# A change to a kernel

A Trainium2 kernel in Tile. Each change is traced through the code before it is run; then its result is given, and at the end why.

## The inputs

From the reference program:

~~~python
D_MODEL = 1024
BATCH = 1
SEQ = 2048
DEPTH = 1
HEAD_DIM = 64
RWKV_HEADS = 4
RWKV_N = 64
RWKV_W = RWKV_HEADS * RWKV_N
RWKV_DECAY_RANK = 64
RWKV_AAA_RANK = 64
RWKV_GATE_RANK = 128
RWKV_LN_EPS = 64e-5
MLSTM_HEADS = 4
MLSTM_DV = 64
MLSTM_DK = 32
MLSTM_W = MLSTM_HEADS * MLSTM_DV
MLSTM_CONV = 4
MLSTM_CHUNK = 64
GATE_SOFTCAP = 15.0
SWA_Q_HEADS = 4
SWA_KV_HEADS = 2
SWA_WINDOW = 128
SWA_W = SWA_Q_HEADS * HEAD_DIM
SWA_KV_W = SWA_KV_HEADS * HEAD_DIM
FOX_HEADS = 4
FOX_W = FOX_HEADS * HEAD_DIM
ATTN_BLOCK = 128
REL_BUCKETS = 32
REL_MAX_DIST = 128
D_FF = 2816
FFN_CONV = 3
NORM_EPS = 1e-6
RWKV_SPLITS = (RWKV_W, RWKV_W, RWKV_W, RWKV_DECAY_RANK, RWKV_AAA_RANK, RWKV_GATE_RANK)
MLSTM_SPLITS = (2 * MLSTM_HEADS * MLSTM_DK, MLSTM_W, MLSTM_W, MLSTM_HEADS, MLSTM_HEADS)
SWA_SPLITS = (SWA_W, SWA_KV_W, SWA_KV_W)
FOX_SPLITS = (FOX_W, FOX_W, FOX_W, FOX_HEADS)
GROUP_SPLITS = (sum(RWKV_SPLITS), sum(MLSTM_SPLITS), sum(SWA_SPLITS), sum(FOX_SPLITS))
~~~

The reference program's inputs, by name, type and shape:

~~~text
x: float32 [1, 2048, 1024]
w_in: float32 [1, 1024, 3084]
w_out: float32 [1, 1024, 1024]
norm_mix_pre: float32 [1, 1024]
norm_mix_post: float32 [1, 1024]
norm_ffn_pre: float32 [1, 1024]
norm_ffn_post: float32 [1, 1024]
rwkv_mu: float32 [1, 1024]
rwkv_w0: float32 [1, 256]
rwkv_w_up: float32 [1, 64, 256]
rwkv_a0: float32 [1, 256]
rwkv_a_up: float32 [1, 64, 256]
rwkv_g_up: float32 [1, 128, 256]
rwkv_k_k: float32 [1, 256]
rwkv_k_a: float32 [1, 256]
rwkv_r_k: float32 [1, 4, 64]
rwkv_ln_w: float32 [1, 256]
rwkv_ln_b: float32 [1, 256]
mlstm_conv_w: float32 [1, 4, 256]
mlstm_conv_b: float32 [1, 256]
mlstm_b_i: float32 [1, 4]
mlstm_b_f: float32 [1, 4]
mlstm_norm: float32 [1, 256]
swa_sinks: float32 [1, 4]
fox_b_f: float32 [1, 4]
rel_bias: float32 [32, 4]
ffn_w_up: float32 [1, 1024, 5632]
ffn_conv_w: float32 [1, 3, 2816]
ffn_conv_b: float32 [1, 2816]
ffn_w_down: float32 [1, 2816, 1024]
~~~

## The kernel

This version passes the check below. Parts that the changes do not touch are left out, as marked.

~~~python
import math
from contextlib import ExitStack
import numpy as np
import concourse.bass as bass
import concourse.tile as tile
from concourse import mybir
F32 = mybir.dt.float32
F16 = mybir.dt.float16
BF16 = mybir.dt.bfloat16
F32R = mybir.dt.float32r
I32 = mybir.dt.int32
AF = mybir.ActivationFunctionType
# ... lines 13 to 17 left out
T, D, P, C, KT = 2048, 1024, 128, 512, 8
NC = T // C
NSUB = C // P
DFF, NF = 2816, 22
W = 256
# ... lines 23 to 118 left out
class Trunk:
# ... lines 120 to 123 left out
    def pool(self, ctx, name, bufs=1, space=None, side=None):
        kw = {} if space is None else {"space": space}
        if side is not None:
# ... lines 127 to 130 left out
    def setup(self):
# ... lines 132 to 163 left out
        by = lambda p, n: [[d.tile([p, C], F32, name=f"{n}{h}{c}") for c in range(NC)] for h in range(4)]
# ... lines 165 to 192 left out
    def split_w(self, pool, tag, srcs, n, ug, bufs=None):
        nc = self.nc
        kw = {} if bufs is None else {"bufs": bufs}
# ... lines 196 to 208 left out
        if ug is None:
# ... lines 210 to 241 left out
    def split_t(self, x, sc, h, out):
        nc = self.nc
        if sc is None:
# ... lines 245 to 251 left out
    def norm_u(self, pool, x, n, grow, U, i, h=None, bufs=1):
        nc = self.nc
        if h is None:
# ... lines 255 to 278 left out
    def stage1(self):
# ... lines 280 to 283 left out
        U = self.U = [up.tile([P, 2, KT, C], F16, name=f"U{c}") for c in range(NC)]
# ... lines 285 to 287 left out
        with ExitStack() as cx:
# ... lines 289 to 296 left out
            def unorm(c):
                self.small = sx
                for i in range(NSUB):
                    x, h = None, None
                    if c < NC - 1:
                        slot = lambda n, k: U[n].rearrange("p s k c -> p (s k c)")[:, k * 2 * D:(k + 1) * 2 * D]
                        x, h = (slot(3, i), slot(2, i)) if c < NC - 2 else (slot(3, i % 2), slot(3, 2 + i % 2))
# ... lines 304 to 313 left out
            for c in range(NC):
                if c < NC - 1:
# ... lines 316 to 321 left out
                if c == NC - 1:
# ... lines 323 to 364 left out
    def rwkv_mix(self, c, j, w, cy):
# ... lines 366 to 369 left out
        if self.carry is None:
# ... lines 371 to 393 left out
    def rwkv_unit(self, c, hp, half):
# ... lines 395 to 584 left out
        if self.ST[hp] is None:
# ... lines 586 to 619 left out
    def fillers(self, ctx):
# ... lines 621 to 629 left out
        def cm(j, fn, cs=range(NC), w=None):
# ... lines 631 to 636 left out
        def tm(srcs, n, fn, cs=range(NC), w=None):
            w = w or self.split_w(fb, "fv", srcs, n * KT, self.ug[:, 0:1], bufs=1)
            for c in cs:
                for i2 in range(2):
# ... lines 641 to 644 left out
                    t0 = c * NSUB + 2 * i2
# ... lines 646 to 649 left out
        def plain(dst, mul):
            def f(c, cs, ps, un):
                z = zs()
                if mul is None:
# ... lines 654 to 702 left out
            return f
        def vparts(dst, sc, pv, n, rs, un):
            z = fp.tile([P, 2, n // 64, 2, 64], F16, name="zp", tag="zs", bufs=4)
            v = pv[:, :, 0:n].rearrange("p i (h d) -> p i h d", d=64)
            for i in range(2):
                nc.scalar.activation(out=z[:, i, :, 0], in_=v[:, i], func=AF.Copy, scale=2.0 ** -20)
                nc.vector.scalar_tensor_tensor(out=z[:, i, :, 1], in0=v[:, i], scalar=2.0 ** -20, in1=z[:, i, :, 0], op0=ALU.mult, op1=ALU.subtract)
            nc.vector.tensor_scalar(out=sc, in0=un, scalar1=2.0 ** 20, scalar2=None, op0=ALU.mult)
            nc.sync.dma_start(out=rows(dst, rs), in_=z.rearrange("p i h n d -> p i (h n d)"))
        def vf(t0, rs, pv, un):
            vparts(self.vF, self.vsc[:, 1:2], pv, 256, rs, un)
        def vg(t0, rs, pv, un):
            vparts(self.vS, self.vsc[:, 0:1], pv, P, rs, un)
            nc.vector.scalar_tensor_tensor(out=self.gt12[:, t0:t0 + 2], in0=pv[:, :, P:P + 12], scalar=un, in1=self.pr["b12"].unsqueeze(1).to_broadcast([P, 2, 12]),
                                           op0=ALU.mult, op1=ALU.add)
        def vm(t0, rs, pv, un):
            for i in range(2):
                z = fp.tile([P, 324], F32, name="vm", tag="zs", bufs=4)
                z65 = z[:, 0:260].rearrange("p (h d) -> p h d", d=65)
                nc.gpsimd.memset(z65[:, :, 64:65], 1.0)
                nc.gpsimd.memset(z[:, 260:324], 0.0)
                nc.scalar.activation(out=z65[:, :, 0:64], in_=pv[:, i].rearrange("p (h d) -> p h d", h=4), func=AF.Copy, scale=un)
                nc.sync.dma_start(out=self.vM[(t0 + i) * P:(t0 + i + 1) * P], in_=z)
        def om(t0, rs, pv, un):
            nu = self.small.tile([P, 1], F32, name="nu")
            nc.vector.tensor_scalar(out=nu, in0=un, scalar1=-1.0, scalar2=None, op0=ALU.mult)
            z = zs()
            nc.scalar.activation(out=z, in_=pv.rearrange("p i n -> p (i n)"), func=AF.Exp, scale=nu)
            self.sigm(z)
            zv = z.rearrange("p (i n) -> p i n", i=2)
            nc.gpsimd.tensor_tensor(out=zv, in0=zv, in1=mnorm.unsqueeze(1).to_broadcast([P, 2, 256]), op=ALU.mult)
            nc.sync.dma_start(out=rows(self.oM, rs), in_=zv)
        A = self.A
        two = lambda a: [x for x in a.rearrange("p (a b) -> a p b", a=2)]
        pieces = lambda a, m: [a[:, i * (a.shape[1] // m):(i + 1) * (a.shape[1] // m)] for i in range(m)]
        tm(pieces(A["w_vg"], 2), 140, vg)
        sf = self.small
        self.gates(cm_)
        self.small = sf
        for n in range(3):
            cm(10 + n, plain(self.zS[n], 0.125 if n < 2 else None))
        with ExitStack() as cs:
            self.swa_setup(cs)
            for c in range(NC):
                self.swa_chunk(c)
            self.small = sf
            tm(pieces(A["w_tm"][0], 2), 256, vm)
            cm(8, conv(0))
            tm(pieces(A["w_tm"][1], 2), 256, om)
            cm(9, conv(1))
            self.o_weights(fb)
        self.mlstm_setup(cm_)
        self.mlstm()
        self.small = sf
        tm(pieces(A["w_tm"][2], 2), 256, vf)
        self.cm_ = cm_
        def heads(n):
            self.small = sf
            cm(15 + n, fk(n))
            cm(13 + n, fq(n))
        heads(0)
        self.fill_heads = heads
    def stage2(self):
        with ExitStack() as co:
            self.cr_.close()
            keep = self.pool(self.ctx, "keep_n")
            self.sn = self.pool(self.ctx, "small_n", bufs=4)
            with ExitStack() as ck:
                self.fk = self.pool(ck, "fk")
                items = [(h, c) for c, hs in ((0, (0, 1)), (1, (0, 1)), (0, (2, 3)), (1, (2, 3)), (2, range(4)), (3, range(4))) for h in hs]
                self.fox_pools(ck, 6, 4, 6)
                self.fox_setup()
                self.fox_items = iter(items)
                self.fox(3, True)
                self.fill_heads(1)
                self.twice = False
                self.cm_.close()
                self.cf.close()
                self.cu.close()
                self.psfs.append(self.pool(ck, "ps_a1", bufs=2, space=PSUM))
# ... lines 783 to 794 stand in the diff
            self.sd = keep.tile([P, 2], F32, name="sd")
            self.sf = keep.tile([P, NC, 2], F32, name="sf")
            u2b = self.pool(self.cb, "u2b")
# ... lines 798 to 804 stand in the diff
        e = pool.tile(list(x.shape), F32, name=name + "e")
        nc.vector.scalar_tensor_tensor(out=e, in0=x, scalar=-1.0, in1=x, op0=ALU.mult, op1=ALU.min)
        nc.scalar.activation(out=e, in_=e, func=AF.Exp)
        nc.scalar.activation(out=e, in_=e, func=AF.Ln, bias=1.0)
        ll = pool.tile(list(x.shape), F32, name=name)
        nc.vector.scalar_tensor_tensor(out=ll, in0=x, scalar=0.0, in1=e, op0=ALU.min, op1=ALU.subtract)
        return ll
    def gates_f(self, kp, psp):
        nc = self.nc
        N = 64
        cst = kp.tile([N, P + 64], F32, name="fcst")
        lo, _ = _COFF["ltri"]
        nc.sync.dma_start(out=cst[:, P:], in_=self.A["cst"][0:N, _CGR["G"][0] + lo:_CGR["G"][0] + lo + 64])
        nc.vector.memset(cst[:, 0:P], 1.0)
        lx = self.logsig(kp, self.gt12[:, :, 8:12], "lx")
        L = kp.tile([P, 4, 16], F32, name="fL")
        nc.vector.tensor_copy(out=L, in_=lx.rearrange("p i h -> p h i"))
        ps = psp.tile([P, C], F32, name="psf", tag="psx")
        nc.tensor.transpose(ps[0:N, 0:P], L.rearrange("p h i -> p (h i)"), self.ident)
        x = kp.tile([N, 2, P], F32, name="fx")
        nc.vector.tensor_copy(out=x[:, 0], in_=ps[0:N, 0:P])
        nc.vector.tensor_tensor_scan(x[:, 1], cst[:, 0:P], x[:, 0], 0.0, ALU.mult, ALU.add)
        xb = x[:, 1]
        ps = psp.tile([P, C], F32, name="psf", tag="psx")
        nc.tensor.matmul(ps[0:N, 0:1], lhsT=cst[:, P:], rhs=xb[:, P - 1:P], start=True, stop=True)
        mp = kp.tile([N, 1], F32, name="fmp")
        nc.vector.tensor_copy(out=mp, in_=ps[0:N, 0:1])
        nc.vector.tensor_scalar(out=xb, in0=xb, scalar1=mp, scalar2=None, op0=ALU.add)
        xh = kp.tile([N, 2, P], F32R, name="fxh")
        nc.vector.tensor_copy(out=xh[:, 0], in_=xb)
        nc.vector.tensor_tensor(out=xh[:, 1], in0=xb, in1=xh[:, 0].bitcast(F32), op=ALU.subtract)
        mo = kp.tile([2, C], F32, name="mone")
        nc.vector.memset(mo, -1.0)
        for h in range(4):
            for c in range(NC):
                nc.scalar.dma_start(out=self.kB[h][c][64:66], in_=mo)
        for n in range(2):
            for h in range(4):
                for c in range(NC):
                    i = 16 * h + NSUB * c
                    nc.sync.dma_start(out=self.kB[h][c][66 + n].rearrange("(i t) -> i t", t=P), in_=xh[i:i + NSUB, n].bitcast(F32))
    def gates_m(self, kp, tp, psp):
        nc = self.nc
        self.consts(kp, "M")
        self.consts(tp, "G")
        g = self.gt12
        N = 64
        e = tp.tile([P, 16, 8], F32, name="ge")
        nc.scalar.activation(out=e, in_=g[:, :, 0:8], func=AF.Exp, scale=2.0 / 15.0)
        nc.vector.tensor_scalar(out=e, in0=e, scalar1=1.0, scalar2=None, op0=ALU.add)
        nc.vector.reciprocal(out=e, in_=e)
        nc.vector.tensor_scalar(out=e, in0=e, scalar1=-30.0, scalar2=15.0, op0=ALU.mult, op1=ALU.add)
        lf = self.logsig(tp, e[:, :, 4:8], "lf")
        L3 = tp.tile([P, 2, 4, 16], F32, name="L3")
        for n, s in enumerate((e[:, :, 0:4], lf)):
            nc.vector.tensor_copy(out=L3[:, n], in_=s.rearrange("p i h -> p h i"))
        ps = psp.tile([P, C], F32, name="psm", tag="psx")
        for n in range(2):
            nc.tensor.transpose(ps[0:N, n * P:(n + 1) * P], L3[:, n].rearrange("p h i -> p (h i)"), self.ident)
        LG = tp.tile([N, 2, P], F32, name="LG")
        nc.scalar.copy(out=LG.rearrange("p n t -> p (n t)"), in_=ps[0:N, 0:2 * P])
        one = tp.tile([N, P], F32, name="one")
        nc.vector.memset(one, 1.0)
        LI, LF = LG[:, 0], LG[:, 1]
        b = tp.tile([N, P], F32, name="gb")
        nc.vector.tensor_tensor_scan(b, one, LF, 0.0, ALU.mult, ALU.add)
        m = tp.tile([N, P], F32, name="gmx")
        nc.vector.tensor_tensor_scan(m, LF, LI, NEG, ALU.add, ALU.max)
        ps = psp.tile([P, C], F32, name="psm", tag="psx")
        nc.tensor.transpose(ps[0:1, 0:N], b[:, P - 1:P], self.ident[0:N, 0:N])
        nc.tensor.transpose(ps[0:1, N:2 * N], m[:, P - 1:P], self.ident[0:N, 0:N])
        r = tp.tile([1, 4, N], F32, name="gr")
        nc.vector.tensor_copy(out=r[:, 0:2].rearrange("p a n -> p (a n)"), in_=ps[0:1, 0:2 * N])
        for h in range(4):
            sl = slice(16 * h, 16 * h + 16)
            nc.vector.tensor_tensor_scan(r[:, 2, sl], r[:, 0, sl], r[:, 1, sl], 0.0, ALU.add, ALU.max)
        nc.vector.memset(r[:, 3], 0.0)
        h16 = lambda t: t.rearrange("p (h i) -> p h i", h=4)
        nc.vector.tensor_copy(out=h16(r[:, 3])[:, :, 1:16], in_=h16(r[:, 2])[:, :, 0:15])
        ps = psp.tile([P, C], F32, name="psm", tag="psx")
# ... lines 885 to 930 left out
    def mlstm(self):
        f = self.mlstm_front(0)
        for t in range(NC * NSUB):
            g = self.mlstm_front(t + 1) if t + 1 < NC * NSUB else None
# ... lines 935 to 1023 left out
    def swa_chunk(self, c):
        nc, wk, pss, small = self.nc, self.sw, self.psx, self.ss
        def front(i):
            t = c * NSUB + i
# ... lines 1028 to 1076 left out
        def back(i, PT, sm, sv):
# ... lines 1078 to 1089 left out
            t = c * NSUB + i
            nc.sync.dma_start(out=self.y[t * P:(t + 1) * P, 512:768], in_=yo.rearrange("p h d -> p (h d)"))
        f = front(0)
        for i in range(NSUB):
            g = front(i + 1) if i + 1 < NSUB else None
# ... lines 1095 to 1102 left out
    def fox_setup(self):
# ... lines 1104 to 1112 left out
        self.V2 = self.fk.tile([P, NC * NSUB, 4, 129], F16, name="FV")
        nc.gpsimd.memset(self.V2[:, :, :, 128:129], 1.0)
        for c in range(NC):
            cs, ts = slice(c * C, (c + 1) * C), slice(c * NSUB, (c + 1) * NSUB)
            for h in range(4):
                nc.scalar.dma_start(out=self.V2[:, ts, h, 0:128], in_=self.vF[cs, h * P:(h + 1) * P].rearrange("(i p) d -> p i d", p=P))
# ... lines 1119 to 1141 left out
    def fox_front(self, hp, c):
        nc, small = self.nc, self.sf
        qa, qb, K = self.ops = self.fox_load(hp, c)
        mx = small.tile([P, NSUB, 4], F32, name="fmx", bufs=3)
        for i in range(NSUB):
            isl = slice(i * P, (i + 1) * P)
            for b in range(c + 1):
# ... lines 1149 to 1155 left out
                if b < c or i < NSUB - 1:
                    yield
        mr = small.tile([P, 2, NSUB], F32R, name="fmr", bufs=3)
        if c > 0:
            mn = small.tile([P, NSUB], F32, name="fmn", bufs=3)
# ... lines 1161 to 1166 left out
        for i in range(NSUB):
            nc.tensor.matmul(ps[64:66, i * P:(i + 1) * P], lhsT=mr[:, :, i].bitcast(F32), rhs=self.ident, start=True, stop=True)
        nc.scalar.copy(out=qb[64:66], in_=ps[64:66])
        yield
    def fox_back(self, hp, c, ops):
        nc, wk, small = self.nc, self.fw, self.sf
        qa, qb, K = ops
        po = [self.pso.tile([P, C], F32, name="pso") for n in range(2)]
        hs = {}
        ns, lag = 4 * (c + 1), 2
        def num(s):
            b, ks = s // NSUB, slice(s % NSUB * P, s % NSUB * P + P)
            o = max(0, s - 4 * c) * P
            ps = self.fox_bank()
            nc.tensor.matmul(ps[:, o:], lhsT=K[b][0][:, ks], rhs=qa[:, o:], start=True, stop=False)
            nc.tensor.matmul(ps[:, o:], lhsT=K[b][1][:, ks], rhs=qb[:, o:], start=False, stop=b < c)
            if b == c:
                nc.tensor.matmul(ps[:, o:o + P], lhsT=self.fmask[:, 0], rhs=self.fmask[:, 1], start=False, stop=True)
            e = wk.tile([P, C], F32, name="fP", bufs=self.fbufs[1])
            nc.scalar.activation(out=e[:, o:], in_=ps[:, o:], func=AF.Exp, scale=-1.0, bias=self.ln2k)
            h = hs[s] = wk.tile([P, 2, C], F16, name="fhl", bufs=self.fbufs[2])
            nc.scalar.copy(out=h[:, 0, o:], in_=e[:, o:])
            eng = nc.gpsimd if s % 3 == 1 else nc.vector
            eng.tensor_tensor(out=h[:, 1, o:], in0=e[:, o:], in1=h[:, 0, o:], op=ALU.subtract)
        def pv(s):
            h = hs.pop(s)
            for i in range(max(0, s - 4 * c), NSUB):
                for n in range(2):
                    nc.tensor.matmul(po[i // 2][:, i % 2 * 129:i % 2 * 129 + 129], lhsT=h[:, n, i * P:(i + 1) * P], rhs=self.V2[:, s, hp],
                                     start=s == 0 and n == 0 and i % 2 == 0, stop=s == 4 * c + i and n == 1 and i % 2 == 1)
            for m in range(2):
                if s == 4 * c + 2 * m + 1:
                    out(m)
        def out(m):
            v = po[m][:, 0:258].rearrange("p (i d) -> p i d", i=2)
            rd = small.tile([P, 2], F32, name="frd", bufs=4)
            nc.vector.reciprocal(out=rd.unsqueeze(2), in_=v[:, :, 128:129])
            nc.vector.tensor_scalar(out=rd, in0=rd, scalar1=self.vsc[:, 1:2], scalar2=None, op0=ALU.mult)
            yo = wk.tile([P, 2, 64], F32, name="yfox", bufs=4)
            nc.scalar.copy(out=yo, in_=v[:, :, 0:64])
            nc.vector.tensor_tensor(out=yo, in0=v[:, :, 64:128], in1=yo, op=ALU.add)
            nc.vector.tensor_tensor(out=yo, in0=yo, in1=rd.unsqueeze(2).to_broadcast([P, 2, 64]), op=ALU.mult)
            r = c * C + m * W
            self.mark = nc.scalar.dma_start(out=self.y[r:r + W, 768 + hp * 64:768 + hp * 64 + 64].rearrange("(i p) d -> p i d", p=P), in_=yo)
        for s in range(ns + lag):
            if s < ns:
                num(s)
            if s >= lag:
                pv(s - lag)
            yield
    def fox(self, n, first=False):
        if first:
            self.item = next(self.fox_items)
            for _ in self.fox_front(*self.item):
                pass
        for _ in range(n):
            it, self.item = self.item, next(self.fox_items, None)
            back = self.fox_back(*it, self.ops)
            front, due = None, 0.0
            if self.item is not None:
                front, ratio = self.fox_front(*self.item), (self.item[1] + 1) / (it[1] + 0.75)
            for _ in back:
                due += ratio if front is not None else 0.0
                while front is not None and due >= 1.0:
                    due -= 1.0
                    if next(front, self) is self:
                        front = None
            for _ in front or ():
                pass
    def o_setup(self, ctx):
        nc = self.nc
        self.U2 = [self.u2p.tile([P, 2, KT, C], F16, name=f"V{c}") for c in range(NC - 1)] + [None]
        self.so = self.small = self.pool(ctx, "small_o", bufs=2, side="right")
        wp = self.pool(ctx, "wo", side="right")
        self.pso2 = self.pool(ctx, "ps_g", bufs=2, space=PSUM, side="right")
        self.row(wp, "post1")
        self.grow2 = self.gain_row(wp, 1)
        self.Wo = []
        for n in range(2):
            t = wp.tile([P, 2, KT, C], F16, name=f"Wo{n}")
            with self.tc.issue_after(self.mark.ins):
                for k in range(KT):
# ... lines 1249 to 1258 stand in the diff
        for n in range(2):
            a = self.A["w_o"][n].rearrange("p (a b) -> a p b", a=8)
            m = self.small.tile([P, 9], F32, name="wm9")
            for i in range(8):
                st = sp.tile([P, C], F32, name="wso")
                nc.sync.dma_start(out=st, in_=a[i])
                nc.vector.tensor_reduce(out=m[:, i:i + 1], in_=st, axis=AX.X, op=ALU.max, apply_absolute_value=True)
            nc.vector.tensor_reduce(out=m[:, 8:9], in_=m[:, 0:8], axis=AX.X, op=ALU.max)
            mm = self.small.tile([P, 1], F32, name="wmm")
            nc.gpsimd.partition_all_reduce(mm, m[:, 8:9], P, RMAX)
            un, sc = self.pow2(mm, 14)
            nc.vector.tensor_copy(out=self.uo[:, n:n + 1], in_=un)
            nc.vector.tensor_copy(out=self.uo[:, 2 + n:3 + n], in_=sc)
            for i in range(8):
                st = sp.tile([P, C], F32, name="wso")
                nc.sync.dma_start(out=st, in_=a[i])
                h = sp.tile([P, 2, C], F16, name="hl_wo")
                nc.scalar.activation(out=h[:, 0], in_=st, func=AF.Copy, scale=self.uo[:, 2 + n:3 + n])
                nc.vector.scalar_tensor_tensor(out=h[:, 1], in0=st, scalar=self.uo[:, 2 + n:3 + n], in1=h[:, 0], op0=ALU.mult, op1=ALU.subtract)
                nc.sync.dma_start(out=self.wO[n, :, :, i], in_=h)
    def o_front(self, t):
        nc, wk, small = self.nc, self.ow, self.so
        self.small = small
        y = wk.tile([P, D], F32, name="y", bufs=2)
        nc.sync.dma_start(out=y, in_=self.y[t * P:(t + 1) * P])
        m = small.tile([P, 1], F32, name="ym")
        nc.vector.tensor_reduce(out=m, in_=y, axis=AX.X, op=ALU.max, apply_absolute_value=True)
        un, sc = self.pow2(m, 14)
        yt = wk.tile([P, 2, KT, P], F16, name="yt", bufs=2)
        self.split_t(y, sc, wk.tile([P, 2, D], F16, name="hl", tag="hl", bufs=2), yt)
        t1 = small.tile([P, 4], F32, name="ot1", bufs=3)
        for n in range(2):
            nc.vector.tensor_tensor(out=t1[:, n:n + 1], in0=self.Wo[n][2], in1=un, op=ALU.mult)
        return yt, t1
    def o_back(self, t, f, nt):
        nc, wk, small = self.nc, self.ow, self.so
        yt, t1 = f
        r = slice(t * P, (t + 1) * P)
        x = wk.tile([P, D], F32, name="xr")
        nc.scalar.dma_start(out=x, in_=self.A["x"][r])
        o = wk.tile([P, D], F32, name="o", bufs=1)
        ss = small.tile([P, 3], F32, name="oss")
        for n in range(2):
            ns = slice(n * C, (n + 1) * C)
            ps = self.pso2.tile([P, C], F32, name="psg2")
            for m in range(0, C, 256):
                self.gemm_tm(ps[:, m:m + 256], (yt[:, 0], yt[:, 1]), slice(0, P), self.Wo[n], m, 256)
            nc.scalar.activation(out=o[:, ns], in_=ps, func=AF.Copy, scale=t1[:, n:n + 1])
            nc.scalar.activation(out=ps, in_=o[:, ns], func=AF.Square, accum_out=ss[:, n:n + 1])
        nxt = None if nt is None else self.o_front(nt)
        nc.vector.tensor_tensor(out=ss[:, 2:3], in0=ss[:, 0:1], in1=ss[:, 1:2], op=ALU.add)
        self.rsqrt(t1[:, 2:3], ss[:, 2:3], 1.0 / D, EPS)
        nc.vector.scalar_tensor_tensor(out=o, in0=o, scalar=t1[:, 2:3], in1=self.pr["post1"], op0=ALU.mult, op1=ALU.mult)
        nc.gpsimd.tensor_tensor(out=x, in0=x, in1=o, op=ALU.add)
        nc.scalar.dma_start(out=self.x2[r], in_=x)
        self.norm_u(wk, x, 1, self.grow2, self.U2[t // NSUB], t % NSUB, bufs=2)
        return nxt
    def combine(self, p, buf, T):
        nc = self.nc
        B = [self.U2[2 * p + c][:, :, 4 * k:4 * k + 4] for c in range(2) for k in range(2)]
        for k in range(4):
            for t in range(0, C, W):
                ts = slice(t, t + W)
                x = buf(2 * k + t // W)
                for n, o in enumerate((0, 2, 1, 3)):
                    nc.gpsimd.tensor_tensor(out=x[:, o], in0=B[n][:, 0, k, ts], in1=B[n][:, 1, k, ts], op=ALU.add)
                for o, a, b in ((0, 1, 0), (1, 3, 1), (3, 3, 0), (2, 2, 3)):
                    nc.vector.tensor_tensor(out=x[:, o], in0=x[:, a], in1=x[:, b], op=ALU.subtract)
                nc.scalar.copy(out=T[:, :, 0, k, ts], in_=x)
                nc.vector.tensor_tensor(out=T[:, :, 1, k, ts], in0=x, in1=T[:, :, 0, k, ts], op=ALU.subtract)
    def stage_n(self):
        nc = self.nc
        self.fD = self.dram.tile([NF, P, T], F32, name="fD")
        with ExitStack() as ctx:
            self.small = self.sn
            self.raw = self.pool(ctx, "raw_n", bufs=1)
            self.wp = self.pool(ctx, "w_n", bufs=2)
            self.wk = self.pool(ctx, "wk_n", bufs=2)
            self.psw = self.pool(ctx, "ps_w", bufs=2, space=PSUM)
            tp = self.pool(ctx, "t1_n", side="right")
            W = {}
# ... lines 1340 to 1380 left out
    def up_split(self, w, mark):
# ... lines 1382 to 1384 left out
        with ExitStack() as c:
            if mark is not None:
# ... lines 1387 to 1389 left out
        W = self.wp.tile([P, 2, 7, C], F16, name="Wup")
# ... lines 1391 to 1461 left out
    def ffn_down(self):
        nc = self.nc
        with ExitStack() as ctx:
# ... lines 1465 to 1475 left out
            def weights(j):
                r = early[0] if j < 3 else st.tile([P, D], F32, name="wdr", bufs=3)
                nc.scalar.dma_start(out=r, in_=self.A["w_dn"][j])
                W = Wd[j]
# ... lines 1480 to 1493 left out
            def out(c, i, ps):
# ... lines 1495 to 1506 left out
                (nc.vector if c == NC - 1 and i == NSUB - 1 else nc.gpsimd).tensor_tensor(out=x, in0=x, in1=o, op=ALU.add)
                nc.sync.dma_start(out=self.out[r], in_=x)
            bank = lambda: ps_.tile([P, C], F32, name="psd")
            ps = [[bank() for n in range(2)] for i in range(NSUB)]
            for j in range(NF):
# ... lines 1512 to 1515 left out
                for i in range(NSUB):
# ... lines 1517 to 1520 left out
            for c in range(1, NC):
                F = [values(c, j) for j in range(NF)]
                for i in range(NSUB):
# ... lines 1524 to 1549 left out
~~~

## The check

Each version is built for the chip and then run in the instruction-level simulator with its race detector on. The run must end, and the outputs must be finite and agree with the reference within bounds. A version can fail by a data race, a semaphore race, a deadlock, NaN or inf, wrong values, a read of memory that it has not written, or a refusal by the build. The simulator fills memory that was never written with NaN and refuses most reads of bytes that still belong to an earlier tile. Tile gives a tile its slot at its first write; tiles of one tag take their slots in the order in which the code first writes them, while other ready work may be reordered; a deadlock over slots is found when the kernel is built.

## Change 1, to the kernel above

~~~diff
--- before.py
+++ after.py
@@ -783,12 +783,9 @@
                 self.u2p = self.pool(self.c2, "u2", side="right")
                 self.o_setup(co)
                 self.fox(3)
-                self.o_tiles(0)
-                self.fox(2)
-                self.o_tiles(1)
-                self.fox(4)
-                self.o_tiles(2)
-                self.fox(4)
+                for n, t in ((1, ((0,),)), (1, ((1,),)), (1, ((2,), 2)), (1, ((3, 4),)), (1, ((5,),)), (1, ((6,),)), (1, ((7,), 7)), (1, ((8, 9),)), (1, ((10,), 10)), (1, ((),))):
+                    self.o_tiles(*t)
+                    self.fox(n)
             self.row(keep, "post2")
             self.mF = keep.tile([P, NC, NF], F32, name="mF")
             self.mD = keep.tile([P, NF], F32, name="mD")
@@ -798,7 +795,7 @@
             self.U2[NC - 1] = u2b.tile([P, 2, KT, C], F16, name="V3")
             self.Tc = [u2b.tile([P, 4, 2, 4, C], F16, name="T0")]
             self.tails = {}
-            self.o_tiles(NC - 1)
+            self.o_tiles(range(11, 16), 15)
             self.combine(0, lambda n: self.ow.tile([P, 4, W], F32, name="xs"), self.Tc[0])
     def logsig(self, pool, x, name):
         nc = self.nc
@@ -1249,10 +1246,12 @@
                     nc.sync.dma_start(out=t[:, :, k], in_=self.wO[n, :, :, k])
             self.Wo.append((t[:, 0], t[:, 1], self.uo[:, n:n + 1]))
         self.ow = self.pool(ctx, "ow", bufs=1, side="right")
-    def o_tiles(self, c):
-        of = self.o_front(c * NSUB)
-        for t in range(c * NSUB, (c + 1) * NSUB):
-            of = self.o_back(t, of, t + 1 if t + 1 < (c + 1) * NSUB else None)
+        self.of = None
+    def o_tiles(self, ts, last=None):
+        for t in ts:
+            if self.of is None:
+                self.of = self.o_front(t)
+            self.of = self.o_back(t, self.of, t + 1 if t != last else None)
     def o_weights(self, sp):
         nc = self.nc
         self.wO = self.dram.tile([2, P, 2, KT, C], F16, name="wO")
~~~

### Trace

1. The hunks in order.
 - Hunk 1 (`stage2`): three whole-chunk `o_tiles` calls and `fox(2)`, `fox(4)`, `fox(4)` become ten pairs of `self.o_tiles(*t)` and `self.fox(n)`. It touches the `y` rows, the `ow` and `small_o` tags, the `ps_g` banks and `self.U2`.
 - Hunk 2: `self.o_tiles(NC - 1)` becomes `self.o_tiles(range(11, 16), 15)`.
 - Hunk 3 (`o_setup`, `o_tiles`): `self.of = None` is added, and `o_tiles` takes a sequence and a `last`, with the prefetch kept in `self.of` between calls.

2. How do the tuples unpack? `(1, ((0,),))` gives `n=1` and `t=((0,),)`, so the call is `o_tiles((0,))`. `(1, ((2,), 2))` gives `o_tiles((2,), 2)`. `(1, ((3, 4),))` gives `o_tiles((3, 4))`. `(1, ((),))` gives `o_tiles(())`, whose loop body never runs. The types are right. `n` and `t` are new locals of `stage2`. The later printed `lambda n:` binds its own `n`, so nothing printed there reads either.

3. Fox count. `items` holds, as (head, chunk): 0 (0,0), 1 (1,0), 2 (0,1), 3 (1,1), 4 (2,0), 5 (3,0), 6 (2,1), 7 (3,1), 8 to 11 chunk 2, 12 to 15 chunk 3. `fox(3, True)` and `fox(3)` run items 0 to 5, and the ten `fox(1)` run 6 to 15. The total is 16, as before (3+3+2+4+4). On the last, `next(self.fox_items, None)` gives None. Then `front` stays None, and `due += ratio if front is not None else 0.0` does not evaluate `ratio`.

4. Does splitting `fox(2)` or `fox(4)` into single calls alter the carried state? At the end of each trip `for _ in front or ()` drains the front. `self.item` and `self.ops` live on the object. `back = self.fox_back(*it, self.ops)` binds the old operands before the next front replaces `self.ops`. A call boundary is therefore the same as a trip boundary.

5. Which `y` rows does each front read, and are all four heads already written in program order? `o_front(t)` reads all D columns of rows t*128 to t*128+127. `fox_back` writes the rows of chunk c in columns 768 onward for one head.
 - Six items done: chunk 0 has items 0, 1, 4, 5, complete. `o_tiles((0,))`: `self.of is None`, front 0, back 0, and nt=1 gives front 1. Rows 0 to 255, complete.
 - Seven done: back 1, front 2. Chunk 0.
 - Eight done (chunk 1 complete through items 2, 3, 6, 7): back 2 with nt None.
 - Nine done: front 3, back 3 with front 4, back 4 with front 5. Tiles 4 and 5 are chunk 1, complete since eight.
 - Ten done: back 5, front 6. Eleven done: back 6, front 7.
 - Twelve done: back 7, `last` = 7, nt None. Chunk 2 is now complete too.
 - Thirteen done: front 8, back 8, front 9, back 9, front 10. Chunk 2.
 - Fourteen done: back 10, `last` = 10, nt None.
 - Fifteen done: the empty call, then the sixteenth item.
 No front precedes its producer. In the first call, the DMA order is that of a write to `self.y` traced before the overlapping read, and Tile makes the dependency for it. The Trainium skill says that two DMAs are ordered only by a completion semaphore; Tile emits that wait from the tracked access.

6. Is every tile done once? In the loop 0, 1, 2, 3, 4, 5, 6, 7, 8, 9, 10; after it 11 to 15. Sixteen tiles, none twice. The carried front must match the tile being handled. After t=0 the carry is front 1, and the next call starts at 1. After 1 it is front 2, next 2. After 2 it is None, next 3. After 4 it is front 5, next 5. After 5 it is 6, next 6. After 6 it is 7, next 7. After 7 it is None, next 8. After 9 it is 10, next 10. After 10 it is None, next 11. After 15 it is None. Every pair agrees, so `yt` never meets the wrong `x` rows.

7. Where do the outputs go? `self.U2[t // NSUB]` with NSUB=4. Tiles 8 to 10 write `U2[2]` inside the `ck` block, and tile 11 writes `U2[2]` after it. `U2[0..2]` come from `self.u2p` on `self.c2`, and no printed line closes it before the late call. Tile 12 needs `U2[3]`, which `o_setup` leaves as None. `self.U2[NC - 1] = u2b.tile(...)` stands before `self.o_tiles(range(11, 16), 15)`, so the first use at t=12 finds it. `combine(0, ...)` reads `U2[0]` and `U2[1]`, filled by tiles 0 to 7.

8. Do the pools of the late call still live? `o_setup(co)` opens `small_o`, `wo`, `ps_g` and `ow` on `co`, the outer stack, which the old code also used after `ck` closed. When `ck` closes `self.of` is None, so nothing is carried over it, and the carry would sit in `co` pools anyway.

9. Can the longer-lived carry exhaust slots? The carry is `yt` (bufs=2) and `ot1` (bufs=3). In `o_back(t)`, the current `yt` and the next exist together, which is two slots. When front t+2 is written, `yt` of t has been read by all its matmuls in back t, which precede back t+1. For `ot1`, t and t+1 are live, under three. `xr` and `o` have one slot each and are taken within one back, whose last reader (`norm_u` or the combine add) precedes the next back. `y` and the front's own `hl` are fully consumed within a front.

10. Does fox between calls need a slot that the carry holds? Fox tiles come from `self.fk`, `self.fw`, `self.sf`, `self.pso` and the banks of `fox_bank`. O tiles come from `ow`, `small_o` and `pso2`. No printed tag is shared. The carry holds no PSUM bank: each `psg2` is written and read inside one back. Fox's held operands were already held over `o_tiles` in the old order. No cycle over slots forms.

11. `self.small` is the riskiest hidden state. `o_front` sets `self.small = small`, but back 2, 7 and 10 now start after a fox call with no new front, and then `self.rsqrt` and `norm_u` run. If fox replaced `self.small`, they would allocate elsewhere. The printed `fox_front` and `fox_back` use `self.sf` through a local, and neither they nor `fox` assign `self.small`. The bodies of `fox_load` and `fox_bank` are not printed, so the pool after them rests on the printed parts. For the late call `self.of` is None, so front 11 resets `self.small` before anything uses it, even though `self.sf` has become a tile by then.

12. Prefetch at 3→4 and 11→12 crosses a chunk boundary, which the old code never did. The front touches only `y` rows, `Wo[n][2]` and its own tiles, none of them indexed by chunk. Rows of tile 12 need chunk 3, complete after item 15. This closes.

13. `self.of = None` stands in `o_setup` after `self.ow`, and `o_setup` runs before the first `o_tiles`, so the attribute exists. `self.mark` is used by `issue_after` in `o_setup`, before the changed lines, and its last value in `stage2` still comes from item 15.

14. PSUM and operand legality: no instruction is new, only its place. Matmuls of O and fox write different pool tiles, so no bank is shared by live tiles. No pool grows, so no space sum changes.

15. Weighing. Order, coverage, carry matching, slots and pool lifetimes all close. The riskiest new access is front 4/5 after nine items and front 8 after thirteen, closed by the item list and the `last` values 2, 7 and 10. What remains is unseen `self.small` handling inside the fox helpers. The forecast is that the version passes.

Verdict before the run: it passes the check (chance of passing: 92 in 100).

### Result

The version passed the check.

## Why change 1 passed

A near version produced NaN or inf:

~~~text
NonfiniteError: ybuf_92 has 8192 nan elements, 6.25%
~~~

From that version to this one:

~~~diff
--- before.py
+++ after.py
@@ -784,5 +784,5 @@
                 self.o_setup(co)
                 self.fox(3)
-                for n, t in ((1, ((0,),)), (1, ((1,),)), (1, ((2,), 2)), (1, ((3, 4),)), (1, ((5,),)), (1, ((6,),)), (1, ((7,), 7)), (1, ((8, 9),)), (1, ((10,), 10))):
+                for n, t in ((1, ((0,),)), (1, ((1,),)), (1, ((2,), 2)), (1, ((3, 4),)), (1, ((5,),)), (1, ((6,),)), (1, ((7,), 7)), (1, ((8, 9),)), (1, ((10,), 10)), (1, ((),))):
                     self.o_tiles(*t)
                     self.fox(n)
~~~

The easiest place to break is the number of fox items. `items` holds 16 pairs and each `fox(n)` finishes n of them. `fox(3, True)` and `fox(3)` finish six, so the loop must finish ten. The last pair, `(1, ((),))`, stores no tile but makes the tenth `self.fox(n)`, whose back half handles the last item, head 3 of chunk 3.

The near version has nine pairs, 15 items. The front half of that last item had run, but its back half never did, so nothing wrote `y` rows 1536 to 2047 in columns 960 to 1023. `o_tiles(range(11, 16), 15)` then loads those rows. A `[P, D]` tile has 131072 elements. One missing head in 128 rows is 128 x 64 = 8192 of them, exactly the 6.25% of the message. The tile is likely the `y` load of tile 12, the first of chunk 3; the message does not name the instruction.

The rule is in the code and the check: every `y` row needs all its heads written before `o_front` reads it, and unwritten memory is NaN. The other fronts respect it: tiles 0 to 3 read chunk 0 after at least six items, tiles 4 to 7 chunk 1 after at least eight, tiles 8 to 11 chunk 2 after at least twelve. The `last` values 2, 7 and 10 stop the prefetch.

The trace in hindsight. The forecast was right. Step 3 decided it by counting six plus ten to 16, and step 5 tied each front in the loop to the finished chunks, with the empty call followed by the sixteenth item. Step 15 ranked the earlier fronts as riskiest, while the near run shows the last item to be the tight count; both were closed. Steps 8 and 10 rest on printed pool names only, and step 11 left open whether the unprinted `fox_load` and `fox_bank` change `self.small`. The pass shows no slot deadlock or wrong value in the simulator from these; it does not show the helpers' text, and a chip run is not run.

To carry over. When a change cuts calls that advance a shared iterator into pieces, add up the items of all calls against the list, and check that every consumer, those after the loop included, reads only rows whose last item is finished.
